# A change to a kernel

A Trainium2 kernel in raw Bass. Each change is traced through the code before it is run; then its result is given, and at the end why.

## The inputs

From the reference program:

~~~python
D_MODEL = 1024
BATCH = 1
SEQ = 1024
DEPTH = 1
CHUNK = 64
HEAD_DIM = 64
SB_HEADS = D_MODEL // 4 // HEAD_DIM
SB_WIDTH = SB_HEADS * HEAD_DIM
SB_BLOCK = 128
LRU_WIDTH = D_MODEL // 2
LRU_BLOCKS = 8
LRU_BLOCK_DIM = LRU_WIDTH // LRU_BLOCKS
LRU_C = 8.0
CONV_WIDTH = 4
SWA_HEADS = D_MODEL // 4 // HEAD_DIM
SWA_KV_HEADS = 2
SWA_GROUP = SWA_HEADS // SWA_KV_HEADS
SWA_WIDTH = SWA_HEADS * HEAD_DIM
SWA_KV_WIDTH = SWA_KV_HEADS * HEAD_DIM
WINDOW = 128
WINDOW_CHUNKS = WINDOW // CHUNK
REL_BUCKETS = 32
REL_MAX_DIST = 128
D_MIX = SB_WIDTH + LRU_WIDTH + SWA_WIDTH
D_IN = 3 * SB_WIDTH + 2 * LRU_WIDTH + SWA_WIDTH + 2 * SWA_KV_WIDTH
D_FF = 4 * D_MODEL
EPS = 1e-6
NEG_INF = -1e30
kernel_name = "hymba_style_sb_rglru_swa_encoder"
_drawn_inputs = setup_inputs
def setup_inputs(seed: int = 0) -> dict:
    key = jax.random.key(seed)
    ks = jax.random.split(key, 20)
    f32 = jnp.float32
    L = DEPTH
    def nrm(k, shape, scale):
        return jax.random.normal(k, shape, f32) * scale
    def gain(k, shape):
        return 1.0 + 0.05 * jax.random.normal(k, shape, f32)
    a0 = jax.random.uniform(ks[10], (L, LRU_WIDTH), f32, 0.9, 0.999)
    return {
        "x": jax.random.normal(ks[0], (BATCH, SEQ, D_MODEL), f32),
        "g_pre_mix": gain(ks[1], (L, D_MODEL)),
        "w_in": nrm(ks[2], (L, D_MODEL, D_IN), D_MODEL ** -0.5),
        "conv_w": nrm(ks[3], (L, CONV_WIDTH, LRU_WIDTH), CONV_WIDTH ** -0.5),
        "conv_b": nrm(ks[4], (L, LRU_WIDTH), 0.01),
        "lru_wa": nrm(ks[5], (L, LRU_BLOCKS, LRU_BLOCK_DIM, LRU_BLOCK_DIM), LRU_BLOCK_DIM ** -0.5),
        "lru_ba": nrm(ks[6], (L, LRU_WIDTH), 0.01),
        "lru_wx": nrm(ks[7], (L, LRU_BLOCKS, LRU_BLOCK_DIM, LRU_BLOCK_DIM), LRU_BLOCK_DIM ** -0.5),
        "lru_bx": nrm(ks[8], (L, LRU_WIDTH), 0.01),
        "lru_lambda": jnp.log(a0) - jnp.log1p(-a0),
        "swa_sinks": nrm(ks[9], (L, SWA_HEADS), 0.5),
        "rel_bias": nrm(ks[11], (REL_BUCKETS, SWA_HEADS), 0.5),
        "g_group": gain(ks[12], (L, D_MIX)),
        "w_out": nrm(ks[13], (L, D_MIX, D_MODEL), D_MIX ** -0.5),
        "g_post_mix": gain(ks[14], (L, D_MODEL)),
        "g_pre_mlp": gain(ks[15], (L, D_MODEL)),
        "w_ff_in": nrm(ks[16], (L, D_MODEL, D_FF), D_MODEL ** -0.5),
        "w_ff_out": nrm(ks[17], (L, D_FF, D_MODEL), D_FF ** -0.5),
        "g_post_mlp": gain(ks[18], (L, D_MODEL)),
    }
def setup_inputs(seed=0):
    import zlib
    import numpy as np
    out = dict(_drawn_inputs(seed))
    spreads = {}
    factors = {'lru_ba': 41.591, 'lru_bx': 29.392, 'swa_sinks': 200.0}
    for name, (base, spread) in spreads.items():
        noise = np.random.default_rng([zlib.crc32(name.encode()), seed]).standard_normal(out[name].shape)
        drawn = base * np.exp(spread * noise) if base else spread * noise
        out[name] = __import__('jax').numpy.asarray(drawn.astype(out[name].dtype))
    for name, factor in factors.items():
        out[name] = (out[name] * factor).astype(out[name].dtype)
    return out
~~~

## The kernel

This version passes the check below. Parts that the changes do not touch are left out, as marked.

~~~python
import math
from contextlib import ExitStack
import numpy as np
import concourse.bass as bass
from concourse import mybir
F32 = mybir.dt.float32
F32R = mybir.dt.float32r
U32 = mybir.dt.uint32
ALU = mybir.AluOpType
ACT = mybir.ActivationFunctionType
AX_X = mybir.AxisListType.X
P = 128
BANK = 512
S = 1024
D = 1024
HEAD = 64
CHUNK = 64
DFF = 4 * D
LRU_TILES = 4
# ... lines 20 to 23 left out
CONV_WIDTH = 4
SCALE = 1.0 / math.sqrt(HEAD)
GELU_C = 2.0 * math.sqrt(2.0 / math.pi)
TOK = S // P
KD = D // P
HALVES = S // BANK
GRANULE = 256
IN_COLS = [768, 1024, 1280, 1536, 0, 256, 512, 1792, 2048]
N_IN = len(IN_COLS)
OUT_K = 4
N_OUT = 4
# ... lines 35 to 37 left out
G0 = N_IN + N_OUT
REL_BUCKETS = 32
REL_SPAN = 3 * CHUNK - 1
def bucket_onehot():
    starts = [0, 1, 2, 3, 4, 5, 6, 7, 8, 12, 16, 23, 32, 46, 64, 91]
    table = np.zeros((REL_BUCKETS, REL_SPAN + 1), np.float32)
    for m in range(REL_SPAN):
        rel = m - (2 * CHUNK - 1)
        bucket = sum(abs(rel) >= s for s in starts) - 1
        table[bucket + (REL_BUCKETS // 2 if rel > 0 else 0), m] = 1.0
    return table
def encoder_layer(nc, x, g_pre_mix, w_in, conv_w, conv_b, lru_wa, lru_ba, lru_wx, lru_bx,
                  lru_lambda, swa_sinks, rel_bias, g_group, w_out, g_post_mix, g_pre_mlp,
                  w_ff_in, w_ff_out, g_post_mlp, onehot, out):
    h_dram = nc.dram_tensor("h_spill", [S, D], F32, kind="Internal").ap()
    rel_dram = nc.dram_tensor("rel_row", [4, REL_SPAN + 1], F32, kind="Internal").ap()
    with ExitStack() as ctx:
        K = 1024
        base = (nc.sbuf_base + 31) // 32 * 32
        ACT_AT, W_AT, STAGE_AT, Y_AT, X_AT, WORK_AT, CONST_AT = (
            base, base + 64 * K, base + 96 * K, base + 104 * K, base + 136 * K,
            base + 176 * K, base + 200 * K)
        cursor = [CONST_AT]
        def at(name, shape, offset, dt=F32):
            return nc.alloc_sbuf_tensor_at(name, shape, dt, offset=offset)
        def const(name, width):
            t = at(name, [P, width], cursor[0])
# ... lines 65 to 67 left out
            return ctx.enter_context(nc.semaphore(name))
        act_hi = at("act_hi", [P, KD, S], ACT_AT, F32R)
        act_lo = at("act_lo", [P, KD, S], ACT_AT + 32 * K, F32R)
        vtok = at("vtok", [P, TOK, 256], ACT_AT)
        cvtok = at("cvtok", [P, TOK, P], ACT_AT + 8 * K)
        cvshift = at("cvshift", [P, TOK, P], ACT_AT + 12 * K)
# ... lines 74 to 83 stand in the diff
        h_back = at("h_back", [P, TOK, D], ACT_AT)
        junk_tail = at("junk_tail", [P, D], ACT_AT + 32 * K)
        w_hi = at("w_hi", [P, 2, 2048], W_AT, F32R)
        w_lo = at("w_lo", [P, 2, 2048], W_AT + 16 * K, F32R)
        stage = at("stage", [P, 2, 1024], STAGE_AT)
        y = at("y", [P, TOK, D], Y_AT)
        xr = at("xr", [P, 10, S], X_AT)
        f_hi = at("f_hi", [P, OUT_K, S], X_AT, F32R)
        f_lo = at("f_lo", [P, OUT_K, S], X_AT + 16 * K, F32R)
        relu = at("relu", [P, 2, S], X_AT + 32 * K)
        work = at("work", [P, 6, S], WORK_AT)
        f_sq = at("f_sq", [P, 2, S], WORK_AT)
# ... lines 96 to 99 left out
        g_pre_mix_c = const("g_pre_mix_c", KD)
        g_pre_mlp_c = const("g_pre_mlp_c", KD)
        g_group_c = const("g_group_c", KD)
        conv_w_c = const("conv_w_c", CONV_WIDTH * LRU_TILES)
        conv_b_c = const("conv_b_c", LRU_TILES)
        ba_c = const("ba_c", LRU_TILES)
        bx_c = const("bx_c", LRU_TILES)
        lam_c = const("lam_c", LRU_TILES)
        lam_t = const("lam_t", LRU_TILES)
        decay_c = const("decay_c", LRU_TILES)
        neg_decay_c = const("neg_decay_c", LRU_TILES)
        sink_c = const("sink_c", 4)
        rel_c = const("rel_c", 4)
# ... lines 113 to 123 left out
        gate_w = work[:, 5, :].rearrange("p (m c f) -> p m c f", m=2, c=LRU_TILES)
        onehot_c = work[0:REL_BUCKETS, 0, 0:REL_SPAN + 1]
        rel_row = work[0:4, 1, 0:REL_SPAN + 1]
        flip = work[0:CHUNK, 3, 0:P]
        rel_slide = work[0:CHUNK, 2, 0:4 * P].rearrange("p (h k) -> p h k", h=4)
        ps = ctx.enter_context(nc.psum_tensor("ps", [P, 8, BANK], F32))
        x_loaded = [sem(f"x_loaded{i}") for i in range(2)]
        gain_loaded, consts_loaded = sem("gain_loaded"), sem("consts_loaded")
# ... lines 132 to 134 left out
        gate_w_zero, gate_w_loaded = sem("gate_w_zero"), sem("gate_w_loaded")
# ... lines 136 to 160 left out
        expo_ready, w_raw, w_masked, pv_done, o_copied = (
            sem("expo_ready"), sem("w_raw"), sem("w_masked"),
            sem("pv_done"), sem("o_copied"))
        sq_summed = sem("sq_summed")
        grp_sq, grp_sum, grp_var, grp_rs0, mix_hi, mix_lo = (
            sem("grp_sq"), sem("grp_sum"), sem("grp_var"), sem("grp_rs0"),
            sem("mix_hi"), sem("mix_lo"))
        y_ready, y_added = sem("y_ready"), sem("y_added")
        xb_loaded = [sem(f"xb_loaded{i}") for i in range(2)]
        rows_loaded, y_scaled, h_ready, h_stored = (
            sem("rows_loaded"), sem("y_scaled"), sem("h_ready"), sem("h_stored"))
# ... lines 172 to 189 left out
        o_t = [work[:, 0, :], work[:, 1, :], *[xr[:, 4 + c, :] for c in range(LRU_TILES)],
# ... lines 191 to 201 left out
        def slot_free(eng, g, q=None, m=None):
            if q is None:
                if 2 <= g < N_IN + 2:
                    eng.wait_ge(proj_ready, 4 * (g - 1))
                elif g >= N_IN + 2:
                    eng.wait_ge(y_ready, banks_out(g - 1 - N_IN))
            elif m == 1:
                eng.wait_ge(y_ready, Y0 + 16 * q)
            elif m < 4:
                eng.wait_ge(hid_ready, 8 * q + 4 * (m - 1))
            else:
                eng.wait_ge(y_ready, Y0 + 16 * q + 8)
        SB = [(p, half, j, max(0, P * j - BANK * half))
              for p in range(2) for half in range(HALVES)
              for j in reversed(range(4 * (half + 1)))]
# ... lines 217 to 222 left out
        def diagonal(s):
            return SB[s][2] * P >= SB[s][1] * BANK
# ... lines 225 to 237 left out
        for s in range(FILL_FROM, len(SB)):
            for slot in range(2):
                for _ in range(2 if slot == 0 or s % 3 else 1):
                    if slot and k == 0 or N_EARLY == FILL_BANKS:
                        break
                    FILL[s][slot].append((N_EARLY, k))
                    k = (k + 1) % OUT_K
                    if k == 0:
                        N_EARLY += 1
                        break
        assert k == 0
        def bank_out(n):
# ... lines 250 to 255 stand in the diff
            def half_granule(dst, src, piece, slot):
                if not (isinstance(piece, int) and piece < 2):
                    sp.wait_ge(w_lo_ready, piece - 1)
                sp.dma_start(dst, src).then_inc(stage_loaded[slot], 16)
            def load_in(g, w, col):
                for s in range(2):
                    half_granule(stage[:, s, :].rearrange("p (k n) -> p k n", k=4),
                                 w[BANK * s:BANK * (s + 1), bass.ds(col, GRANULE)]
                                 .rearrange("(k p) n -> p k n", p=P), 2 * g + s, s)
            def load_out(g, w, rows, col):
                for s in range(2):
                    half_granule(stage[:, s, :].rearrange("p (k n) -> p k n", k=2),
                                 w[bass.ds(rows[s], 2 * P), col:col + BANK]
                                 .rearrange("(k p) n -> p k n", p=P), 2 * g + s, s)
            for half in range(2):
                for i in range(4 * half, 4 * half + 4):
# ... lines 272 to 277 stand in the diff
                    sp.wait_ge(rel_copied, 1)
                    sp.dma_start(rel_dram, rel_row).then_inc(rel_stored, 16)
                    sp.wait_ge(rel_stored, 16)
                    sliding = bass.AP(rel_dram.tensor, 0, [[1, CHUNK], [REL_SPAN + 1, 4], [1, P]])
# ... lines 282 to 289 stand in the diff
                    .then_inc(xb_loaded[0], 16)
            sp.wait_ge(mix_lo, KD)
            sp.wait_ge(grp_sq, KD)
            for i in range(4):
                sp.dma_start(work[:, i, :], x[0, P * (i + 4):P * (i + 5), :])\
                    .then_inc(xb_loaded[1], 16)
            sp.wait_ge(grp_var, 3)
            sp.dma_start(work[:, 4, :], g_post_mix.partition_broadcast(P)).then_inc(rows_loaded, 16)
            load_in(G0, w_ff_in[0], 0)
            load_in(G0 + 1, w_ff_in[0], GRANULE)
            for i in range(TOK):
                sp.wait_ge(h_ready, i + 1)
                sp.dma_start(h_dram[P * i:P * (i + 1), :], y[:, i, :]).then_inc(h_stored, 16)
            sp.wait_ge(h_ready, TOK)
            sp.wait_ge(rows_loaded, 16)
            sp.dma_start(work[:, 4, :], g_post_mlp.partition_broadcast(P)).then_inc(rows_loaded, 16)
            load_out(G0 + 2, w_ff_out[0], (0, 2 * P), 0)
            load_out(G0 + 3, w_ff_out[0], (0, 2 * P), 512)
            with sp.Fori(1, N_STEPS) as q:
                g = G0 + 4 * q
# ... lines 310 to 312 left out
                load_out(g + 2, w_ff_out[0], rows, 0)
                load_out(g + 3, w_ff_out[0], rows, 512)
            sp.wait_ge(h_stored, 16 * TOK)
            sp.wait_ge(hid_ready, 8 * N_STEPS)
            sp.dma_start(h_back[:, :, :], h_dram.rearrange("(i p) d -> p i d", p=P))\
                .then_inc(h_loaded, 16)
            for i in range(TOK):
                sp.wait_ge(out_ready, i + 1)
                sp.dma_start(out[0, P * i:P * (i + 1), :], y[:, i, :]).then_inc(out_stored, 16)
            sp.wait_ge(out_stored, 16 * TOK)
        N_CONST_LOADS = 10
        @block.gpsimd
        def _(pool):
# ... lines 326 to 335 left out
            nc.gpsimd.memset(gate_w, 0.0).then_inc(gate_w_zero, 1)
# ... lines 337 to 343 left out
            for c in range(LRU_TILES):
                g = xr[:, 4 + c, :]
                poly = work[:, 4, :]
# ... lines 347 to 350 left out
                after(nc.gpsimd.tensor_scalar(poly, poly, 0.044715, 1.0, ALU.mult, ALU.add))
                nc.gpsimd.tensor_tensor(poly, poly, g, ALU.mult).then_inc(gelu_poly, 1)
            def sum_squares(grp, tiles):
                pool.wait_ge(grp_sq, sum(len(x) for x in GROUPS[:grp + 1]))
                while len(tiles) > 1:
                    for a, b in zip(tiles[0::2], tiles[1::2]):
                        ins = nc.gpsimd.tensor_tensor(a, a, b, ALU.add)
# ... lines 358 to 361 left out
            sum_squares(0, [xr[:, c, :] for c in range(LRU_TILES)])
            pool.wait_ge(win_out, 4)
            after(nc.gpsimd.memset(neg_ones[:, :], -1.0))
            nc.gpsimd.affine_select(out=neg_tri[:, :], in_=neg_ones[:, :], compare_op=ALU.is_ge,
# ... lines 366 to 376 left out
            for s, (p, half, j, c0) in enumerate(SB):
                if diagonal(s):
                    pool.wait_ge(log_raw, s + 1)
                    keep_before(sb_l[:, s % 2, :, c0:c0 + P]).then_inc(log_masked, 1)
                if s:
                    weights_mask(s - 1)
                if s == 1:
# ... lines 384 to 390 stand in the diff
                                        x_again[:, i, :] if i < 4 else work[:, i - 4, :],
                                        ALU.add).then_inc(h_ready, 1)
            pool.wait_ge(h_loaded, 16)
            for i in range(TOK):
                pool.wait_ge(out_scaled, i + 1)
                nc.gpsimd.tensor_tensor(y[:, i, :], y[:, i, :], h_back[:, i, :], ALU.add)\
                    .then_inc(out_ready, 1)
        @block.tensor
        def _(pe):
            def three_passes(dst, stat, mov, first, last):
# ... lines 401 to 408 stand in the diff
                    elif k == 0:
                        pe.wait_ge(h_ready, 4 * (half + 1))
                    if t >= 4:
                        pe.wait_ge(u_lo_ready, first + t - 3)
                    elif first:
                        pe.wait_ge(y_added, Y0 - 3 + t)
                    for i in range(4):
                        mm = nc.tensor.transpose(ps[:, 4 + t % 4, P * i:P * (i + 1)],
                                                 y[:, 4 * half + i, P * k:P * (k + 1)], ident[:, :])
                    mm.then_inc(xt_ready, 1)
            def feature_major(slot, n, half, last_inc, first=None, g=None):
                whi, wlo = w_slot(w_hi, slot, "in"), w_slot(w_lo, slot, "in")
                for k in range(KD):
                    if first is not None:
                        pe.wait_ge(u_lo_ready, first + KD * half + k + 1)
# ... lines 424 to 426 left out
                    toks = slice(BANK * half, BANK * (half + 1))
                    mm = three_passes(ps[:, 2 * n + half, :],
                                      (whi[:, k, cols], wlo[:, k, cols]),
                                      (act_hi[:, k, toks], act_lo[:, k, toks]),
                                      k == 0, k == KD - 1)
                mm.then_inc(last_inc, 1)
# ... lines 433 to 440 stand in the diff
                    pe.wait_ge(tables_ready, 1)
                for i in range(TOK):
                    mm = nc.tensor.matmul(ps[:, 6 + i // 4, P * (i % 4):P * (i % 4 + 1)],
                                          rstd[:, i:i + 1].to_broadcast([P, P]), ident[:, :],
                                          start=True, stop=True)
                mm.then_inc(rs_spread, 1)
                feature_major(g % 2, 1, 1, inc)
            def token_major(slot, a_hi, a_lo, s, ks, bank, first=0, last=OUT_K - 1):
                whi, wlo = w_slot(w_hi, slot, "out"), w_slot(w_lo, slot, "out")
                for k in ks:
                    toks = slice(P * s, P * (s + 1))
                    mm = three_passes(ps[:, bank, :],
                                      (a_hi[:, k, toks], a_lo[:, k, toks]),
                                      (whi[:, k, :], wlo[:, k, :]), k == first, k == last)
                return mm
            pe.wait_ge(flip_ready, 1)
            def gates(c):
                pe.wait_ge(conv_ready, c + 1)
                if c == 0:
                    pe.wait_ge(gate_w_loaded, 16 * 16)
# ... lines 461 to 463 left out
                for m in range(2):
                    for half in range(HALVES):
                        mm = nc.tensor.matmul(ps[:, 4 + 2 * m + half, :], gate_w[:, m, c, :],
                                              work[:, 0, BANK * half:BANK * (half + 1)],
# ... lines 468 to 470 left out
            pe.wait_ge(consts_loaded, 16 * N_CONST_LOADS)
            nc.tensor.matmul(ps[0:4, 4, 0:REL_SPAN + 1], rel_c[0:REL_BUCKETS, :], onehot_c,
                             start=True, stop=True).then_inc(rel_summed, 1)
            for g in range(1, N_IN):
                pe.wait_ge(w_lo_ready, 2 * (g + 1))
                for half in range(HALVES):
                    for n in range(2):
                        pe.wait_ge(proj_copied, 4 * g + 2 * half + n - 3)
                        feature_major(g % 2, n, half, proj_ready)
                if g == 1:
                    pe.wait_ge(rel_back, 16)
                    pe.wait_ge(rel_copied, 1)
                    nc.tensor.matmul(ps[:, 5, :], flip, work[0:CHUNK, 2, 0:4 * P], start=True,
                                     stop=True).then_inc(band_ready, 1)
                if 2 <= g < 2 + LRU_TILES:
                    gates(g - 2)
            def group_sums(grp, bank, squares):
                pe.wait_ge(sq_summed, grp + 1)
                for i in range(TOK):
                    mm = nc.tensor.matmul(ps[:, bank, i:i + 1], squares[:, P * i:P * (i + 1)],
                                          ones[:, :], start=i == 0, stop=True,
                                          skip_group_check=True)
                mm.then_inc(grp_sum, 1)
# ... lines 494 to 504 left out
            def window_scores(h):
# ... lines 506 to 508 left out
                if h == 0:
                    pe.wait_ge(proj_copied, 4 * N_IN)
# ... lines 511 to 560 left out
            def scores(s):
                p, half, j, c0 = SB[s]
# ... lines 563 to 594 left out
            def weighted(s):
                p, half, j, c0 = SB[s]
                masked(pe, s, w_raw, w_masked)
                if first_of_chain(s):
                    if chain_of(s):
                        pe.wait_ge(o_copied, chain_of(s))
                    else:
                        pe.wait_ge(win_pt, 4)
                for a in range(2):
                    mm = nc.tensor.matmul(
                        ps[HEAD * a:HEAD * (a + 1), 4, c0:],
                        vtok[:, j, P * p + HEAD * a:P * p + HEAD * (a + 1)],
# ... lines 607 to 609 left out
            def recurrent_out(n, ks=range(OUT_K)):
                g, s = divmod(n, TOK)
                if s == 0 and ks[0] == 0:
                    pe.wait_ge(w_lo_ready, 2 * (N_IN + g + 1))
                if ks[0]:
                    pass
                elif n == 0:
                    pe.wait_ge(mix_lo, 4)
                    pe.wait_ge(grp_var, 2)
                elif n < N_EARLY:
                    pe.wait_ge(y_added, n)
                elif n < N_EARLY + 4:
                    if n == N_EARLY:
                        pe.wait_ge(y_added, N_EARLY)
                        pe.wait_ge(carry_copied, adds(len(SB) - 1))
                    if bank_out(n) == 4:
                        pe.wait_ge(o_copied, 4)
                else:
                    pe.wait_ge(y_added, n - 3)
                mm = token_major((N_IN + g) % 2, f_hi, f_lo, s, ks, bank_out(n))
                if ks[-1] == OUT_K - 1:
                    mm.then_inc(y_ready, 1)
            scores(0)
            pe.wait_ge(tables_ready, 2)
            for s in range(len(SB)):
# ... lines 635 to 641 left out
                if s:
                    weighted(s - 1)
                if s == 2:
                    group_sums(1, 5, work[:, 4, :])
                for n, k in FILL[s][1]:
                    recurrent_out(n, [k])
# ... lines 648 to 665 stand in the diff
                    if first and a == 0:
                        first_granule(2 * KD, G0, hid_ready)
                        continue
                    pe.wait_ge(w_lo_ready, 2 * (g + 1))
                    for half in range(HALVES):
                        for n in range(2):
                            pe.wait_ge(hid_relu, 4 * q + 2 * a + n - 1)
                            feature_major((G0 + a) % 2, n, half, hid_ready)
                for c in range(2):
                    slot = (G0 + c) % 2
                    g = G0 + 4 * q + 2 + c
                    pe.wait_ge(w_lo_ready, 2 * (g + 1))
                    def bank_free(s):
                        pe.wait_ge(y_added, Y0 + 16 * q + 8 * c + s - 3)
                    if c == 0:
                        for s in range(2):
# ... lines 682 to 684 left out
                            token_major(slot, f_hi, f_lo, s, range(OUT_K - 1), 4 + s % 4)
                        pe.wait_ge(hid_lo, 4 * q + 4)
                        for s in range(2):
                            token_major(slot, f_hi, f_lo, s, [OUT_K - 1], 4 + s % 4)\
                                .then_inc(y_ready, 1)
                    for s in range(2 if c == 0 else 0, TOK):
                        bank_free(s)
                        token_major(slot, f_hi, f_lo, s, range(OUT_K), 4 + s % 4)\
                            .then_inc(y_ready, 1)
# ... lines 694 to 697 left out
        def _(act):
# ... lines 699 to 703 left out
            def split_hi(g, slot, q=None, m=None):
                slot_free(act, g, q, m)
                for s in range(2):
                    act.wait_ge(stage_loaded[s], 16 * (g + 1))
                    nc.scalar.copy(w_hi[:, slot, 1024 * s:1024 * (s + 1)], stage[:, s, :])\
                        .then_inc(w_hi_ready, 1)
            n_squares = [0]
            def squares(i, junk):
                if n_squares[0]:
                    act.wait_ge(sumsq_ready, n_squares[0])
                n_squares[0] += 1
                nc.scalar.activation(junk, y[:, i, :], ACT.Square,
                                     accum_out=sumsq[:, i:i + 1]).then_inc(sumsq_ready, 1)
            def first_rsqrt(cols, ready):
# ... lines 718 to 721 left out
                after(nc.scalar.activation(ln_var[:, cols], sumsq[:, cols], ACT.Ln,
                                           scale=1.0 / D, bias=eps_c[:, :]))
                nc.scalar.activation(rs0[:, cols], ln_var[:, cols], ACT.Exp, scale=-0.5)\
# ... lines 725 to 731 left out
            def group_rsqrt(grp):
                cols = slice(TOK * grp, TOK * (grp + 1))
                act.wait_ge(grp_var, grp + 1)
                after(nc.scalar.activation(ln_var[:, cols], var[:, cols], ACT.Ln))
                nc.scalar.activation(rs0[:, cols], ln_var[:, cols], ACT.Exp, scale=-0.5)\
                    .then_inc(grp_rs0, 1)
            def round_inputs(first, half, gain):
                for k in range(KD):
                    t = first + KD * half + k
                    act.wait_ge(xt_ready, t + 1)
                    nc.scalar.activation(act_hi[:, k, BANK * half:BANK * (half + 1)],
                                         ps[:, 4 + t % 4, :], ACT.Copy, scale=gain[:, k:k + 1])\
                        .then_inc(u_hi_ready, 1)
# ... lines 745 to 771 stand in the diff
            split_hi(0, 0)
            act.wait_ge(eps_ready, 1)
            for i in range(4):
                squares(i, work[:, 4, :])
            act.wait_ge(x_loaded[1], 64)
            for i in range(4, TOK):
                squares(i, work[:, 4, :])
# ... lines 779 to 785 left out
            def recurrent(c):
                a, b, cc, dd, poly = (work[:, 0, :], xr[:, c, :], work[:, 1, :], work[:, 2, :],
                                      work[:, 4, :])
                act.wait_ge(gates_ready, c + 1)
                nc.scalar.activation(b, ps[:, 4:6, :], ACT.Sigmoid,
                                     bias=ba_c[:, c:c + 1]).then_inc(gate_sig, 1)
# ... lines 792 to 796 left out
                nc.scalar.activation(cc, ps[:, 6:8, :], ACT.Sigmoid,
                                     bias=bx_c[:, c:c + 1]).then_inc(gate_sig, 1)
                act.wait_ge(gelu_poly, c + 1)
                nc.scalar.activation(poly, poly, ACT.Sigmoid, scale=GELU_C).then_inc(gelu_sig, 1)
                act.wait_ge(gate_sig, 2 * c + 2)
                nc.scalar.activation(dd, b, ACT.Tanh, scale=decay_c[:, c:c + 1])\
                    .then_inc(decay_ready, 1)
                act.wait_ge(decay_ready, 2 * c + 1)
                nc.scalar.activation(b, b, ACT.Exp, scale=neg_decay_c[:, c:c + 1])\
# ... lines 806 to 808 left out
            for g in range(N_IN):
# ... lines 810 to 815 left out
                if 3 <= g < 3 + LRU_TILES:
                    recurrent(g - 3)
                if g == 3 + LRU_TILES:
                    act.wait_ge(lru_done, LRU_TILES)
                    for c in range(LRU_TILES):
                        nc.scalar.activation(xr[:, c, :], o_t[2 + c], ACT.Square)\
# ... lines 822 to 830 left out
            def window_exp(h):
# ... lines 832 to 834 left out
                nc.scalar.activation(sink_e[:, TOK * b:TOK * (b + 1)],
                                     m_row[:, TOK * b:TOK * (b + 1)], ACT.Exp, scale=-1.0,
                                     bias=sink_c[:, h:h + 1]).then_inc(win_exp, 1)
            window_exp(0)
            window_exp(1)
            group_rsqrt(0)
            for h in range(4):
# ... lines 842 to 846 left out
                if h % 2:
                    act.wait_ge(win_out, h + 1)
                    nc.scalar.copy(o_t[6 + h // 2], ps[:, 6:8, :].rearrange("p b n -> p (b n)"))\
# ... lines 850 to 852 left out
                nc.scalar.activation(f_hi[:, h, :], o_t[2 + h], ACT.Copy,
                                     scale=g_group_c[:, 2 + h:3 + h]).then_inc(mix_hi, 1)
            act.wait_ge(win_copied, 2)
            for n in range(2):
                nc.scalar.activation(work[:, 4 + n, :], o_t[6 + n], ACT.Square)\
                    .then_inc(grp_sq, 1)
            def weights_exp(s):
                c0 = SB[s][3]
                act.wait_ge(expo_ready, s + 1)
                if s >= 2:
                    act.wait_ge(pv_done, s - 1)
# ... lines 864 to 869 stand in the diff
                nc.scalar.copy(o_t[p][:, BANK * half:BANK * (half + 1)], ps[:, 4, :])\
                    .then_inc(o_copied, 1)
            for s in range(len(SB)):
                c0 = SB[s][3]
                e = sb_e[:, s % 2, :, c0:]
                act.wait_ge(z_abs, s + 1)
# ... lines 876 to 879 left out
                if not first_of_chain(s):
                    c1 = SB[s - 1][3]
                    act.wait_ge(carry_ready, carries(s - 1))
                    if adds(s) > 1:
                        act.wait_ge(carry_added, adds(s) - 1)
                    nc.scalar.copy(sb_carry[:, :, c1:], ps[:, 6:8, c1:]).then_inc(carry_copied, 1)
                if s >= 2 and last_of_chain(s - 2):
                    output_copy(s - 2)
                if s == 4:
# ... lines 889 to 900 stand in the diff
                split_hi(N_IN + 2, N_IN % 2)
            group_rsqrt(2)
            split_hi(N_IN + 3, (N_IN + 1) % 2)
            split_hi(G0, G0 % 2)
            for j in range(4):
                act.wait_ge(y_added, banks_out(3) + 4 * (j + 1))
# ... lines 907 to 915 stand in the diff
            round_inputs(2 * KD, 1, g_pre_mlp_c)
            spread_copy()
            def hidden(q, n):
                act.wait_ge(hid_relu, 4 * q + n + 1)
                act.wait_ge(y_ready, Y0 + 16 * q)
                nc.scalar.activation(f_hi[:, n, :], relu[:, n % 2, :], ACT.Square)\
                    .then_inc(hid_hi, 1)
            def mlp_step(q, last):
                g = G0 + 4 * q
                split_hi(g + 1, (G0 + 1) % 2, q, 1)
                hidden(q, 0)
                hidden(q, 1)
                split_hi(g + 2, G0 % 2, q, 2)
                hidden(q, 2)
                hidden(q, 3)
                split_hi(g + 3, (G0 + 1) % 2, q, 3)
                if not last:
                    split_hi(g + 4, G0 % 2, q, 4)
# ... lines 934 to 938 left out
            for j in range(4):
                act.wait_ge(y_added, Y0 + 16 * (N_STEPS - 1) + 8 + 2 * (j + 1))
                for i in (2 * j, 2 * j + 1):
                    squares(i, junk_tail[:, :])
                first_rsqrt(slice(2 * j, 2 * j + 2), 7 + j)
        @block.vector
        def _(dve):
# ... lines 946 to 950 left out
            def split_lo(g, slot):
                for s in range(2):
                    dve.wait_ge(w_hi_ready, 2 * g + s + 1)
                    cols = slice(1024 * s, 1024 * (s + 1))
                    nc.vector.tensor_tensor(w_lo[:, slot, cols], stage[:, s, :],
                                            w_hi[:, slot, cols].bitcast(F32), ALU.subtract)\
                        .then_inc(w_lo_ready, 1)
            def newton(cols):
# ... lines 959 to 961 left out
                after(nc.vector.tensor_scalar(t, t, -0.5, 1.5, ALU.mult, ALU.add))
# ... lines 963 to 969 left out
            def group_variance(grp, bank):
                cols = slice(TOK * grp, TOK * (grp + 1))
                dve.wait_ge(grp_sum, grp + 1)
                nc.vector.tensor_scalar(var[:, cols], ps[:, bank, 0:TOK],
                                        1.0 / (P * len(GROUPS[grp])), EPS, ALU.mult, ALU.add)\
                    .then_inc(grp_var, 1)
            def group_rsqrt(grp):
                dve.wait_ge(grp_rs0, grp + 1)
                after(newton(slice(TOK * grp, TOK * (grp + 1))))
# ... lines 979 to 990 left out
            dve.wait_ge(consts_loaded, 16 * N_CONST_LOADS)
# ... lines 992 to 1040 left out
            def copy_scaled(g, half, n):
                dve.wait_ge(proj_ready, 4 * g + 2 * half + n + 1)
                toks = slice(BANK * half, BANK * (half + 1))
                src = ps[:, 2 * n + half, :]
                scale = SCALE if g in (4, 7) else 1.0
# ... lines 1046 to 1109 left out
            def rest_group(n, k, hi, lo, at_k):
                dve.wait_ge(mix_hi, n + 1)
                nc.vector.scalar_tensor_tensor(
                    out=lo[:, at_k, :], in0=o_t[k], scalar=g_group_c[:, k:k + 1],
                    in1=hi[:, at_k, :].bitcast(F32), op0=ALU.mult, op1=ALU.subtract)\
                    .then_inc(mix_lo, 1)
# ... lines 1116 to 1120 left out
            group_rsqrt(0)
            window_norm(1)
            for h in range(2, 4):
                window_max(h)
                rest_group(h - 2, h, f_hi, f_lo, h - 2)
            for h in range(2, 4):
                window_norm(h)
                rest_group(h, h + 2, f_hi, f_lo, h)
# ... lines 1129 to 1134 left out
            def recurrent_row(n):
                g, s = divmod(n, TOK)
                dve.wait_ge(y_ready, n + 1)
                dst = (y_early if s < 4 else y)[:, s, BANK * g:BANK * (g + 1)]
                nc.vector.tensor_scalar(dst, ps[:, bank_out(n), :], rstd[:, s:s + 1], None,
                                        ALU.mult).then_inc(y_added, 1)
            minus_abs(0)
            for s in range(len(SB)):
# ... lines 1143 to 1147 left out
                nc.vector.scalar_tensor_tensor(
                    out=sb_l[:, s % 2, :, c0:], in0=ps[:, 2 * (s % 2):2 * (s % 2) + 2, c0:],
                    scalar=0.0, in1=sb_e[:, s % 2, :, c0:], op0=ALU.max, op1=ALU.add)\
                    .then_inc(log_raw, 1)
                if not first_of_chain(s):
# ... lines 1153 to 1156 left out
                    nc.vector.tensor_tensor(z, z, sb_carry[:, :, c1:], ALU.add)\
                        .then_inc(carry_added, 1)
                for n in range(early(s - 1) if s else 0, early(s)):
                    recurrent_row(n)
                if s + 1 < len(SB):
                    minus_abs(s + 1)
                if s == 3:
                    group_variance(1, 5)
                if s == 5:
# ... lines 1166 to 1182 stand in the diff
                                               in1=row_g, op0=ALU.mult, op1=ALU.mult)\
                    .then_inc(inc, 1)
            def norm_pair(j, ready, inc):
                rsqrt(slice(2 * j, 2 * j + 2), ready)
                for i in (2 * j, 2 * j + 1):
                    scaled_row(i, work[:, 4, :], inc)
            for g in range(2, N_OUT):
                cols = slice(BANK * (g % 2), BANK * (g % 2 + 1))
                for s in range(TOK):
                    for grp in (1, 2):
                        n = banks_out(g) + 2 * s + grp - 1
# ... lines 1194 to 1199 stand in the diff
                            in1=(y_early if grp == 1 and s < 4 else y)[:, s, cols],
                            op0=ALU.mult, op1=ALU.add).then_inc(y_added, 1)
                    if g == 3 and s % 2 and s > 1:
# ... lines 1203 to 1213 stand in the diff
            dve.wait_ge(rs_row_ready, 2)
            dve.wait_ge(h_stored, 16 * TOK)
            def hidden(q, n, start):
                b = n % 2
                dve.wait_ge(hid_ready, 8 * q + 4 * (n // 2) + 3 + n % 2)
                if not (start and n < 2):
# ... lines 1220 to 1232 left out
            def add_y(q, c, s, start):
                cols = slice(BANK * c, BANK * (c + 1))
                dve.wait_ge(y_ready, Y0 + 16 * q + 8 * c + s + 1)
                if start:
                    nc.vector.tensor_copy(y[:, s, cols], ps[:, 4 + s % 4, :])\
                        .then_inc(y_added, 1)
                else:
                    nc.vector.tensor_tensor(y[:, s, cols], ps[:, 4 + s % 4, :], y[:, s, cols],
                                            ALU.add).then_inc(y_added, 1)
            def mlp_step(q, start=False, last=False):
                g = G0 + 4 * q
                split_lo(g + 1, (G0 + 1) % 2)
                hidden(q, 0, start)
                hidden(q, 1, start)
                split_lo(g + 2, G0 % 2)
                hidden(q, 2, start)
                hidden(q, 3, start)
                split_lo(g + 3, (G0 + 1) % 2)
                for s in range(TOK):
                    add_y(q, 0, s, start)
                if not last:
                    split_lo(g + 4, G0 % 2)
                for s in range(TOK):
                    add_y(q, 1, s, start)
                    if last and s % 2 and s > 1:
# ... lines 1258 to 1281 left out
~~~

## The check

Each version is built for the chip and then run in the instruction-level simulator with its race detector on. The run must end, and the outputs must be finite and agree with the reference within bounds. A version can fail by a data race, a semaphore race, a deadlock, NaN or inf, wrong values, a read of memory that it has not written, or a refusal by the build. The simulator fills memory that was never written with NaN and refuses most reads of bytes that still belong to an earlier tile.

## Change 1, to the kernel above

~~~diff
--- before.py
+++ after.py
@@ -74,10 +74,10 @@
         sb_e = at("sb_e", [P, 2, 2, BANK], ACT_AT + 16 * K)
         sb_l = at("sb_l", [P, 2, 2, BANK], ACT_AT + 24 * K)
         sb_w = at("sb_w", [P, 2, 2, BANK], ACT_AT + 32 * K)
-        neg_tri = at("neg_tri", [P, P], ACT_AT + 8 * K)
-        neg_ones = at("neg_ones", [P, P], ACT_AT + 8 * K + 512)
+        sb_carry = at("sb_carry", [P, 2, BANK], X_AT + 32 * K)
+        neg_tri = at("neg_tri", [P, P], X_AT + 36 * K)
+        neg_ones = at("neg_ones", [P, P], X_AT + 36 * K + 512)
         x_again = at("x_again", [P, 4, D], ACT_AT + 16 * K)
-        sb_carry = at("sb_carry", [P, 2, BANK], ACT_AT + 12 * K)
         y_early = at("y_early", [P, 4, D], ACT_AT + 48 * K)
         swa_p = at("swa_p", [P, 2, TOK, P], ACT_AT + 44 * K)
         swa_pt = at("swa_pt", [P, 2, TOK, P], ACT_AT + 52 * K)
@@ -250,6 +250,7 @@
             return 5 if n < N_EARLY else 4 + n % 4
         def early(s):
             return sum(k == OUT_K - 1 for slots in FILL[:s] for slot in slots for _, k in slot)
+        MIX_STEPS = (8, 10)
         SPLIT_STEP = next((s for s in range(len(SB)) if early(s) >= TOK), len(SB))
         @block.sync
         def _(sp):
@@ -272,6 +273,27 @@
                     sp.dma_start(y[:, i, :], x[0, P * i:P * (i + 1), :])\
                         .then_inc(x_loaded[half], 16)
                 load_in(half, w_in[0], IN_COLS[half])
+            sp.dma_start(onehot_c, onehot).then_inc(consts_loaded, 16)
+            sp.dma_start(rel_c[0:REL_BUCKETS, :], rel_bias).then_inc(consts_loaded, 16)
+            with nc.allow_non_contiguous_dma(reason="small vectors of one element a partition"):
+                for dst, src in ((g_pre_mlp_c, g_pre_mlp), (g_group_c, g_group)):
+                    sp.dma_start(dst[:, :], src[0].rearrange("(k p) -> p k", p=P))\
+                        .then_inc(consts_loaded, 16)
+                for dst, src in ((conv_b_c, conv_b), (ba_c, lru_ba), (bx_c, lru_bx),
+                                 (lam_c, lru_lambda)):
+                    sp.dma_start(dst[:, :], src[0].rearrange("(c p) -> p c", p=P))\
+                        .then_inc(consts_loaded, 16)
+                sp.dma_start(conv_w_c[:, :].rearrange("p (w c) -> p w c", w=CONV_WIDTH),
+                              conv_w[0].rearrange("w (c p) -> p w c", p=P))\
+                    .then_inc(consts_loaded, 16)
+            sp.dma_start(sink_c[:, :], swa_sinks.partition_broadcast(P))\
+                .then_inc(consts_loaded, 16)
+            sp.wait_ge(gate_w_zero, 1)
+            for m, w in enumerate((lru_wa, lru_wx)):
+                for blk in range(2 * LRU_TILES):
+                    r = HEAD * (blk % 2)
+                    sp.dma_start(gate_w[r:r + HEAD, m, blk // 2, r:r + HEAD], w[0, blk])\
+                        .then_inc(gate_w_loaded, 16)
             for g in range(2, N_IN):
                 load_in(g, w_in[0], IN_COLS[g])
                 if g == 2:
@@ -282,8 +304,8 @@
                     sp.dma_start(rel_slide, sliding).then_inc(rel_back, 16)
             for n in range(2):
                 load_out(N_IN + n, w_out[0], (2 * P, 4 * P), 512 * n)
-            load_out(N_IN + 2, w_out[0], (6 * P, 0), 0)
-            load_out(N_IN + 3, w_out[0], (6 * P, 0), 512)
+            load_out(N_IN + 2, w_out[0], (0, 6 * P), 0)
+            load_out(N_IN + 3, w_out[0], (0, 6 * P), 512)
             sp.wait_ge(expo_ready, len(SB))
             for i in range(4):
                 sp.dma_start(x_again[:, i, :], x[0, P * i:P * (i + 1), :])\
@@ -384,7 +406,7 @@
                     sum_squares(1, [work[:, 4, :], work[:, 5, :]])
             weights_mask(len(SB) - 1)
             sum_squares(2, [work[:, 4, :], work[:, 5, :]])
-            for i in range(TOK):
+            for i in range(TOK - 2):
                 pool.wait_ge(xb_loaded[i // 4], 64)
                 pool.wait_ge(y_scaled, i + 1)
                 nc.gpsimd.tensor_tensor(y[:, i, :], y[:, i, :],
@@ -401,8 +423,8 @@
                 nc.tensor.matmul(dst, stat[0], mov[0], start=first, stop=False)
                 nc.tensor.matmul(dst, stat[0], mov[1], start=False, stop=False)
                 return nc.tensor.matmul(dst, stat[1], mov[0], start=False, stop=last)
-            def turn_inputs(first, half):
-                for k in range(KD):
+            def turn_inputs(first, half, ks=range(KD)):
+                for k in ks:
                     t = KD * half + k
                     if k == 0 and first == 0:
                         pe.wait_ge(x_loaded[half], 64)
@@ -433,8 +455,9 @@
             def first_granule(first, g, inc):
                 turn_inputs(first, 0)
                 feature_major(g % 2, 0, 0, inc, first, g)
+                turn_inputs(first, 1, range(4))
                 feature_major(g % 2, 1, 0, inc)
-                turn_inputs(first, 1)
+                turn_inputs(first, 1, range(4, KD))
                 feature_major(g % 2, 0, 1, inc, first, g)
                 pe.wait_ge(rstd_ready, 1 if first == 0 else 6)
                 if first == 0:
@@ -648,18 +671,18 @@
             weighted(len(SB) - 1)
             for n in range(N_EARLY, 2 * TOK):
                 recurrent_out(n)
-            group_sums(2, 0, work[:, 4, :])
             for g in range(2, N_OUT):
                 slot = (N_IN + g) % 2
                 pe.wait_ge(w_lo_ready, 2 * (N_IN + g + 1))
-                pe.wait_ge(mix_lo, KD)
                 for s in range(TOK):
                     n = banks_out(g) + 2 * s
-                    for part in range(2):
-                        pe.wait_ge(y_added, n + part - 3)
-                        token_major(slot, act_hi, act_lo, s, (2 * part, 2 * part + 1),
-                                    bank_out(n + part), first=2 * part, last=2 * part + 1)\
-                            .then_inc(y_ready, 1)
+                    for i, k in enumerate((2, 0)):
+                        pe.wait_ge(mix_lo, 6 + 2 * i)
+                        pe.wait_ge(y_added, n + i - 3)
+                        token_major(slot, act_hi, act_lo, s, (k, k + 1), bank_out(n + i),
+                                    first=k, last=k + 1).then_inc(y_ready, 1)
+                    if g == 2 and s == 0:
+                        group_sums(2, 0, work[:, 4, :])
             def mlp_step(q, first):
                 for a in range(2):
                     g = G0 + 4 * q + a
@@ -745,27 +768,6 @@
             with nc.allow_non_contiguous_dma(reason="one element a partition"):
                 act.dma_start(g_pre_mix_c[:, :], g_pre_mix[0].rearrange("(k p) -> p k", p=P))\
                     .then_inc(gain_loaded, 16)
-            act.dma_start(onehot_c, onehot).then_inc(consts_loaded, 16)
-            act.dma_start(rel_c[0:REL_BUCKETS, :], rel_bias).then_inc(consts_loaded, 16)
-            with nc.allow_non_contiguous_dma(reason="small vectors of one element a partition"):
-                for dst, src in ((g_pre_mlp_c, g_pre_mlp), (g_group_c, g_group)):
-                    act.dma_start(dst[:, :], src[0].rearrange("(k p) -> p k", p=P))\
-                        .then_inc(consts_loaded, 16)
-                for dst, src in ((conv_b_c, conv_b), (ba_c, lru_ba), (bx_c, lru_bx),
-                                 (lam_c, lru_lambda)):
-                    act.dma_start(dst[:, :], src[0].rearrange("(c p) -> p c", p=P))\
-                        .then_inc(consts_loaded, 16)
-                act.dma_start(conv_w_c[:, :].rearrange("p (w c) -> p w c", w=CONV_WIDTH),
-                              conv_w[0].rearrange("w (c p) -> p w c", p=P))\
-                    .then_inc(consts_loaded, 16)
-            act.dma_start(sink_c[:, :], swa_sinks.partition_broadcast(P))\
-                .then_inc(consts_loaded, 16)
-            act.wait_ge(gate_w_zero, 1)
-            for m, w in enumerate((lru_wa, lru_wx)):
-                for blk in range(2 * LRU_TILES):
-                    r = HEAD * (blk % 2)
-                    act.dma_start(gate_w[r:r + HEAD, m, blk // 2, r:r + HEAD], w[0, blk])\
-                        .then_inc(gate_w_loaded, 16)
             nc.scalar.preload_act_table_set("natural_log_exp_and_others")
             act.wait_ge(gain_loaded, 16)
             round_inputs(0, 0, g_pre_mix_c)
@@ -864,6 +866,9 @@
                 nc.scalar.activation(sb_w[:, s % 2, :, c0:],
                                      ps[:, 2 * (s % 2):2 * (s % 2) + 2, c0:], ACT.Exp)\
                     .then_inc(w_raw, 1)
+            def round_group(k, at_k):
+                nc.scalar.activation(act_hi[:, at_k, :], o_t[k], ACT.Copy,
+                                     scale=g_group_c[:, k:k + 1]).then_inc(mix_hi, 1)
             def output_copy(s):
                 p, half = SB[s][:2]
                 act.wait_ge(pv_done, s + 1)
@@ -889,12 +894,13 @@
                     group_rsqrt(1)
                 if s == SPLIT_STEP:
                     split_hi(N_IN + 2, N_IN % 2)
+                if s in MIX_STEPS:
+                    round_group(MIX_STEPS.index(s) + 6, MIX_STEPS.index(s) + 2)
             weights_exp(len(SB) - 1)
             output_copy(len(SB) - 1)
             act.wait_ge(o_copied, 4)
-            for n, k in enumerate((6, 7, 0, 1)):
-                nc.scalar.activation(act_hi[:, n, :], o_t[k], ACT.Copy,
-                                     scale=g_group_c[:, k:k + 1]).then_inc(mix_hi, 1)
+            for k in range(2):
+                round_group(k, k)
             for n in range(2):
                 nc.scalar.activation(work[:, 4 + n, :], o_t[n], ACT.Square).then_inc(grp_sq, 1)
             if SPLIT_STEP == len(SB):
@@ -907,9 +913,13 @@
                 for i in (2 * j, 2 * j + 1):
                     squares(i, work[:, 5, :])
                 first_rsqrt(slice(2 * j, 2 * j + 2), 2 + j)
+                if j >= 2:
+                    for i in (2 * j - 4, 2 * j - 3):
+                        act.wait_ge(h_ready, i + 1)
+                        squares(i, work[:, 5, :])
             act.wait_ge(y_ready, Y0)
             round_inputs(2 * KD, 0, g_pre_mlp_c)
-            for i in range(TOK):
+            for i in range(4, TOK):
                 act.wait_ge(h_ready, i + 1)
                 squares(i, work[:, 5, :])
             first_rsqrt(slice(0, TOK), 6)
@@ -1166,17 +1176,17 @@
                     group_rsqrt(1)
                 if s == SPLIT_STEP:
                     split_lo(N_IN + 2, N_IN % 2)
+                if s in MIX_STEPS:
+                    n = MIX_STEPS.index(s)
+                    rest_group(4 + n, 6 + n, act_hi, act_lo, 2 + n)
             left = list(range(early(len(SB) - 1), 2 * TOK))
-            for i, k in enumerate((6, 7, 0, 1)):
-                if left:
-                    recurrent_row(left.pop(0))
-                rest_group(4 + i, k, act_hi, act_lo, i)
+            for k in range(2):
+                recurrent_row(left.pop(0))
+                rest_group(6 + k, k, act_hi, act_lo, k)
             for n in left:
                 recurrent_row(n)
             if SPLIT_STEP == len(SB):
                 split_lo(N_IN + 2, N_IN % 2)
-            group_variance(2, 0)
-            group_rsqrt(2)
             def scaled_row(i, row_g, inc):
                 row = y[:, i, :]
                 nc.vector.scalar_tensor_tensor(out=row, in0=row, scalar=rstd[:, i:i + 1],
@@ -1194,6 +1204,9 @@
                         dve.wait_ge(y_ready, n + 1)
                         if grp == 2 or s >= 4:
                             dve.wait_ge(y_added, n)
+                        if g == 2 and s == 0 and grp == 2:
+                            group_variance(2, 0)
+                            group_rsqrt(2)
                         nc.vector.scalar_tensor_tensor(
                             out=y[:, s, cols], in0=ps[:, bank_out(n), :],
                             scalar=rstd[:, TOK * grp + s:TOK * grp + s + 1],
@@ -1203,11 +1216,16 @@
                         if s == 3:
                             dve.wait_ge(rows_loaded, 16)
                         norm_pair(s // 2 - 1, s // 2 + 1, y_scaled)
-                if g < N_OUT - 1:
-                    split_lo(N_IN + g + 1, (N_IN + g + 1) % 2)
-                else:
-                    split_lo(G0, G0 % 2)
+                    if g == 3 and s == 0:
+                        split_lo(G0, G0 % 2)
+                if g == 2:
+                    split_lo(N_IN + 3, (N_IN + 3) % 2)
             norm_pair(3, 5, y_scaled)
+            dve.wait_ge(y_scaled, TOK)
+            dve.wait_ge(h_ready, TOK - 2)
+            for i in range(TOK - 2, TOK):
+                nc.vector.tensor_tensor(y[:, i, :], y[:, i, :], work[:, i - 4, :], ALU.add)\
+                    .then_inc(h_ready, 1)
             rest_inputs(2 * KD, 0, g_pre_mlp_c)
             rsqrt(slice(0, TOK), 6)
             rest_inputs(2 * KD, 1, g_pre_mlp_c)
~~~

### Trace

1. The diff in order.
- Moves `sb_carry`, `neg_tri` and `neg_ones` from ACT_AT+8K..16K to X_AT+32K..37K.
- Adds `MIX_STEPS = (8, 10)`.
- Issues the constant and gate-weight loads from sync rather than scalar.
- Swaps the rows of the last two `w_out` granules.
- Pool does six of the eight residual adds; the vector engine does the last two.
- `turn_inputs` gains `ks`, and `first_granule` interleaves it.
- PE runs `k=(2, 0)` with `mix_lo` waits 6 and 8, and `group_sums(2, 0)` moves inside g=2.
- Scalar rounds tiles 6 and 7 at steps 8 and 10, and squares rows 0..3 early.
- Vector mirrors these, moves `group_variance(2, 0)` and `split_lo(G0)`, and adds rows 6 and 7.

2. Space. `xr` is 10 tiles of 4 KiB, X_AT..+40K. `sb_carry` takes 2·512·4 = 4 KiB at +32K, and `neg_tri` and `neg_ones` take 512 bytes each at +36K, inside tiles 8 and 9. `f_hi` and `f_lo` end at +32K. `relu` shares the bytes but is written in the MLP, which PE reaches only after the SB loop. Does a live value sit in `xr[:, 8]` or `xr[:, 9]`? Pool writes `neg_ones` after `pool.wait_ge(win_out, 4)`, and scalar copies the carry after its own `win_out` waits, so window operands are finished. SB queries and keys should not be there: `y_early` replaces only rows 0..3 of `y`, which suggests they occupy `y[0..3]`. The places of `o_t[6]` and `o_t[7]` are on a left-out line; `work[:, 2]` and `work[:, 3]` would fit. That remains unseen.

3. Early tiles. `act_hi[:, 2]` and `[:, 3]` cover ACT_AT+8K..16K: `cvtok` and `cvshift`, read by the window phase, and the old places of the three moved tensors. That explains the move. `act_lo[:, 2]` and `[:, 3]` cover +40K..48K; `sb_w` ends at +40K, `y_early` starts at +48K, and `swa_p` (44K..52K) is a window buffer. Vector writes `act_lo` only after `dve.wait_ge(mix_hi, n + 1)`, which follows scalar's `win_out` waits. Tiles 0 and 1 overlap `vtok` and `sb_w`, and are still written after `o_copied` 4.

4. Counts. `mix_hi` and `mix_lo`: four in the window phase, 5 and 6 at steps 8 and 10, 7 and 8 at the end. `SB` has 2·(4+8) = 24 steps, so both steps exist. Can the two engines block each other at step 8? Vector waits there after `log_raw`, `carry_added` and `minus_abs(9)`, which are what scalar step 8 needs. Existing `group_rsqrt(1)` at s=5 has the same shape, and scalar's printed waits for step 8 ask for nothing later from vector.

5. Weights and groups. Rows `(0, 6 * P)` put SB rows at k=0,1 and window rows at k=2,3, agreeing with `round_group(k, k)` and `MIX_STEPS.index(s) + 2`. PE's i=0 is k=2, the window group; vector's first bank uses grp 1, whose squares are those of `o_t[6]` and `o_t[7]`. `mix_lo` 6 covers tiles 2 and 3, and 8 covers 0 and 1. Values agree.

6. Group 2 statistics. PE issues `group_sums(2, 0)` after n=16 and n=17, whose waits are `y_added` 13 and 14. Vector adds n=16, waits `y_ready` 18, then takes the variance; scalar answers `grp_rs0`. None needs a later vector result. Sync's `grp_var` 3 wait also follows. The list `left` now pops twice unguarded; `N_EARLY` is partly left out, so its length cannot be formed.

7. `split_lo(G0)` at g=3, s=0. Granule 13's stage loads wait for `w_lo_ready` 25 and 26, from `split_lo(12)` after g=2. `split_hi(13)` needs `y_ready` at `banks_out(3)`, the end of g=2, which also frees slot 1 of PE reads. No cycle.

8. Constant loads on sync. Ten loads match `N_CONST_LOADS`, and sixteen gate blocks match `16 * 16`. They come after `load_in(1)`, which waits for `w_lo_ready` 1 and 2. Could `dve.wait_ge(consts_loaded, ...)` precede `split_lo(0)`? That would be a cycle. The calls around that wait are left out. An early split is expected but not shown. `gate_w_zero` comes from a Pool memset. Completion was already semaphore-based: the Trainium skill's DMA page says only the full count means landed, so scalar could not rely on having issued them.

9. Turning. The early half-1 transposes are t=8..11, needing `u_lo_ready` up to first+8, all from half 0. They use banks 4..7; `feature_major` uses 0..3. In the MLP pass they need `h_ready` 8, and vector finishes both adds before `rest_inputs(2 * KD, 0, ...)`, so nothing circles.

10. Residual adds. Does vector read `work[:, 2]` and `[:, 3]` without `xb_loaded[1]`? Pool waits `xb_loaded[1]` 64 at i=4 before its fifth increment, and vector waits `h_ready` 6. The same wait separates Pool's six increments from vector's two, so waits for 7 and 8 have one meaning. `dve.wait_ge(y_scaled, TOK)` orders vector's own in-place rows.

11. Early squares. At j=2 scalar waits `h_ready` 1 and 2; vector scales those rows at g=3, s=3, needing only ready value 2 from j=0. Rewriting `sumsq[:, 0]` follows `h_ready`, which follows `y_scaled` and that pair's `rsqrt`. Rows 2 and 3 at j=3 follow `norm_pair(1)` at s=5. The later loop starts at 4, so each row is squared once, in order with `sumsq_ready`.

12. Forecast. No printed line yields a fault. The riskiest new access is vector's read of `work[:, 2]`, closed through `dve.wait_ge(h_ready, TOK - 2)`. Residual doubt lies in unseen `o_t[6]` and the place of vector's constants wait. A pass is expected.

Verdict before the run: it passes the check (chance of passing: 80 in 100).

### Result

The version failed with a data race.

~~~text
PsumBankConflict: PSUM bank conflict (core 0): PE WRITE(ps) and the earlier Activation READ(ps) both use PSUM bank 4, partitions 0-31, and nothing orders them: the earlier instruction is Activation instruction #212 and engine PE is only synchronized with Activation instructions through #211.
Prior Instruction I-4013 : ACT TensorCopy wait:S[pv_done]>=24 out=[dt.float32@work_74_set+1536:[[6144, 128], [1, 512]]] in=[dt.float32@ps_set+2048:[[4096, 128], [1, 512]]]  update:S[o_copied]++1
Current Instruction I-2282 :  PE Matmult wait:S[y_added]>=13 out=[dt.float32@ps_set+2048:[[4096, 128], [1, 512]]] in=[dt.float32r@w_hi_66_set+3072:[[4096, 128], [1, 512]], dt.float32r@act_hi_49_set+2048:[[8192, 128], [1, 128]]] start_tensor_calc=True stop_tensor_calc=False tile_size=(128, 128) tile_position=(0, 0) 
~~~

## Trying a fix

PE's matmul, with `y_added` 13 and `act_hi` offset 2048 (tile 2), is the g=2 call with n=16, i=0, k=2, so it writes bank 4. Activation's earlier read of bank 4 is `output_copy(len(SB) - 1)`, waiting `pv_done` 24. The old `pe.wait_ge(mix_lo, KD)` covered it: the last `mix_hi` and `mix_lo` increments follow `act.wait_ge(o_copied, 4)`. The new order, `(2, 0)` with `mix_lo` 6, needs only the tiles of `MIX_STEPS`, before that copy. `recurrent_out` has an `o_copied` wait for bank 4, but this call bypasses it, and the rows before n=16 likely use banks 5 to 7. A repair can supply PE's wait for `o_copied` 4 before the g loop. That keeps the window tiles first; raising 6 to 8 would undo the split.

~~~diff
--- before.py
+++ after.py
@@ -672,4 +672,5 @@
             for n in range(N_EARLY, 2 * TOK):
                 recurrent_out(n)
+            pe.wait_ge(o_copied, 4)
             for g in range(2, N_OUT):
                 slot = (N_IN + g) % 2
~~~

The fourth `o_copied` increment is the last output copy, so the wait orders n=16 behind that read of bank 4. It adds no cycle: the copy needs `pv_done` 24, which PE issues in `weighted(len(SB) - 1)` before this point. No count changes. Banks 5 to 7 keep their `y_added` and `carry_copied` waits. A later fault in the residual adds or early squares could still have been hidden, but their printed counts agree, so a pass is likely. Chance of passing: 85 in 100.

The patched version passed the check.

The run confirms that the race is gone and that no other fault lay behind it in the simulator; the patched version was not run on a chip. The patch cures the fault. It gives up the overlap of the first k=2 product with the final output copy, which was the fault itself; products may still start before tiles 0 and 1 are ready. "Likely use banks 5 to 7" was a guess at left-out lines; the reported race bears it out, since a bank-4 row from `N_EARLY` to 15 would have made PE wait for `o_copied` 4 before n=16.

## Why change 1 failed

A matmul may write a PSUM bank and quadrant only when other engines' earlier reads there are ordered before it. Before the change a second line protected the bank as well: `group_sums(2, 0)` stood ahead of the g loop and waited for squares issued after scalar's own `o_copied` wait. The Trainium skill's PSUM page says a TensorE write overlapping a ScalarE read of one bank and quadrant raises an error and spoils the read.

The trace in hindsight. Steps 5 and 6 stopped short. Step 5 checked `mix_lo` 6 and 8 only against the operands they guard. Step 6 noted "n=16 and n=17, whose waits are `y_added` 13 and 14" and asked only whether they could deadlock, not who last used the output bank. Step 1 did not list the removed `pe.wait_ge(mix_lo, KD)`, so its second duty was not looked for.

The printed code gave the bank by arithmetic, 4 + 16 % 4 = 4, and showed the final `output_copy(len(SB) - 1)` after the loop that holds steps 8 and 10. The guard in `recurrent_out` could be relied on only if a bank-4 row lay between `N_EARLY` and 15.

Step 12 therefore named the wrong riskiest access and expected a pass. Step 4 also misstates one need: scalar step 8 waits for `z_abs` 9, which by the count comes from `minus_abs(8)` in vector step 7, not from `minus_abs(9)`; its conclusion that the two engines do not block each other stands. The counts in steps 7, 9 and 10 hold, and the patched version keeps them.

To carry over. When a wait is weakened from a full count to a partial one, or a call that waits is moved later, list every access the old wait ordered through other engines, including the last reader of each PSUM bank and quadrant about to be written.
